# A change to a kernel

A Trainium2 kernel in raw Bass for eight cores. Each change is traced through the code before it is run; then its result is given, and at the end why.

## The inputs

From the reference program:

~~~python
D_MODEL = 1024
BATCH = 8
SEQ = 2048
DEPTH = 4
FOX_HEAD_DIM = 64
FOX_WIDTH = D_MODEL // 2
N_FOX_HEADS = FOX_WIDTH // FOX_HEAD_DIM
CONV_WIDTH = D_MODEL // 2
CONV_KERNEL = 3
N_MEM_HEADS = 4
MEM_HEAD_DIM = 128
MEM_WIDTH = N_MEM_HEADS * MEM_HEAD_DIM
MEM_TOKENS = 256
D_FF = -(-(8 * D_MODEL) // (3 * 256)) * 256
Q_BLOCK = 128
EPS = 1e-6
IN_SPLITS = (FOX_WIDTH, FOX_WIDTH, FOX_WIDTH, N_FOX_HEADS, CONV_WIDTH, CONV_WIDTH, CONV_WIDTH, D_MODEL, D_MODEL)
IN_WIDTH = sum(IN_SPLITS)
kernel_name = "fox_shortconv_gated_hybrid"
def setup_inputs(seed: int = 0) -> dict:
    key = jax.random.key(seed)
    ks = jax.random.split(key, 24)
    L, D = DEPTH, D_MODEL
    def w(k, shape, fan_in):
        return jax.random.normal(k, shape, jnp.float32) * (fan_in ** -0.5)
    def gain(k, shape):
        return 1.0 + 0.05 * jax.random.normal(k, shape, jnp.float32)
    return {
        "x": jax.random.normal(ks[0], (BATCH, SEQ, D), jnp.float32),
        "mem": jax.random.normal(ks[1], (BATCH, MEM_TOKENS, D), jnp.float32),
        "norm_mix": gain(ks[2], (L, D)),
        "w_in": w(ks[3], (L, D, IN_WIDTH), D),
        "b_f": 2.0 + 0.5 * jax.random.normal(ks[4], (L, N_FOX_HEADS), jnp.float32),
        "q_gain": gain(ks[5], (L, FOX_HEAD_DIM)),
        "k_gain": gain(ks[6], (L, FOX_HEAD_DIM)),
        "conv_w": w(ks[7], (L, CONV_KERNEL, CONV_WIDTH), CONV_KERNEL),
        "w_up_a": w(ks[8], (L, FOX_WIDTH, D), FOX_WIDTH),
        "w_up_b": w(ks[9], (L, CONV_WIDTH, D), CONV_WIDTH),
        "w_o": w(ks[10], (L, D, D), 2 * D),
        "norm_mem_q": gain(ks[11], (L, D)),
        "norm_mem_kv": gain(ks[12], (L, D)),
        "w_cq": w(ks[13], (L, D, MEM_WIDTH), D),
        "w_ckv": w(ks[14], (L, D, 2 * MEM_WIDTH), D),
        "cq_gain": gain(ks[15], (L, MEM_HEAD_DIM)),
        "ck_gain": gain(ks[16], (L, MEM_HEAD_DIM)),
        "w_co": w(ks[17], (L, MEM_WIDTH, D), MEM_WIDTH),
        "norm_ffn": gain(ks[18], (L, D)),
        "w_gu": w(ks[19], (L, D, 2 * D_FF), D),
        "w_down": w(ks[20], (L, D_FF, D), D_FF),
    }
~~~

## The kernel

This version passes the check below. Parts that the changes do not touch are left out, as marked.

~~~python
import numpy as np
import ml_dtypes
from contextlib import ExitStack
import concourse.bass as bass
import concourse.mybir as mybir
from concourse.bass_utils import run_bass_kernel_spmd
F32 = mybir.dt.float32
BF16 = mybir.dt.bfloat16
AF = mybir.ActivationFunctionType
ALU = mybir.AluOpType
D = 1024
T = 2048
DEPTH = 4
NB = 8
MEMT = 256
DFF = 2816
NCH = DFF // 128
EPS = 1e-6
ENGS = ("pe", "act", "dve", "pool", "sp")
class Res:
    __slots__ = ("w", "r", "tw", "tr", "live")
    def __init__(self):
        self.w = None
        self.r = {}
        self.tw = 0.0
        self.tr = 0.0
        self.live = None
# ... lines 28 to 37 left out
    def key(self):
        return self.dma_sem if self.dma_sem is not None else self.eng
class Sched:
    def __init__(self):
        self.all = []
        self.dma_keys = []
        self.last_dma = {}
        self.dma_eng = {}
# ... lines 46 to 76 left out
    def emit(self, nc, es, final_waits=()):
# ... lines 78 to 110 left out
        for e in ENGS:
            sems[e] = es.enter_context(nc.semaphore("sem_" + e))
        for k in self.dma_keys:
            sems[k] = es.enter_context(nc.semaphore("dsem_" + k))
# ... lines 115 to 122 left out
        block = es.enter_context(nc.Block())
# ... lines 124 to 140 left out
class Tile:
    __slots__ = ("ap", "lo", "hi", "rs", "name")
    def __init__(self, ap, lo, hi, name):
        self.ap = ap
        self.lo = lo
        self.hi = hi
        self.rs = lo + hi
        self.name = name
class Pool:
    def __init__(self, items):
        self.free = list(items)
    def get(self):
        best = min(self.free, key=lambda t: max(max(r.tw, r.tr) for r in t.rs))
        self.free.remove(best)
        return best
    def put(self, t):
        self.free.append(t)
    def t_avail(self):
        return min(max(max(r.tw, r.tr) for r in t.rs) for t in self.free)
class U:
    __slots__ = ("eng", "ev", "rd", "take", "space")
    def __init__(self, eng, ev=(), rd=(), take=(), space=()):
        self.eng = eng
        self.ev = ev
        self.rd = rd
        self.take = take
        self.space = space
class Thread:
    __slots__ = ("gen", "prio", "u", "name", "group", "slack")
# ... lines 170 to 176 left out
def flat(xs):
    out = []
    for x in xs:
        if isinstance(x, Res):
            out.append(x)
        elif isinstance(x, Tile):
            out.extend(x.rs)
        else:
            out.extend(flat(x))
    return out
def _host_consts():
    cb = np.zeros((128, 12 * 128), np.float32)
    cb[:64, 0:64] = 1.0 / 64
    cb[64:, 64:128] = 1.0 / 64
    cb[:, 128:256] = 1.0 / 128
    cb[:, 256:384] = 1.0 / 1024
    cb[:, 384:512] = 1.0
    for h in range(8):
        base = 64 if h % 2 == 0 else 0
        q0 = 512 + (h // 2) * 128 + base
        k0 = 512 + (4 + h // 2) * 128 + base
        for j, r in enumerate((h, 32 + h, 64 + h)):
            cb[r, q0 + j] = -1.0
            cb[r, k0 + 3 + j] = 1.0
        for j in range(3):
            cb[96, q0 + 3 + j] = 1.0
            cb[96, k0 + j] = 1.0
    return cb.astype(ml_dtypes.bfloat16)
PV_GMIX, PV_GMQ, PV_GMKV, PV_GFFN = 0, 32, 64, 96
PV_QG, PV_KG, PV_CQG, PV_CKG = 128, 132, 136, 140
PV_CONV = 144
PV_BF = 192
PV_N = 196
def _host_pvec(inp):
    pv = np.zeros((128, PV_N), np.float32)
    p = np.arange(128)
    for l in range(DEPTH):
        for k in range(8):
            pv[:, PV_GMIX + l * 8 + k] = inp["norm_mix"][l, k * 128 + p]
            pv[:, PV_GMQ + l * 8 + k] = inp["norm_mem_q"][l, k * 128 + p]
            pv[:, PV_GMKV + l * 8 + k] = inp["norm_mem_kv"][l, k * 128 + p]
            pv[:, PV_GFFN + l * 8 + k] = inp["norm_ffn"][l, k * 128 + p]
        pv[:, PV_QG + l] = inp["q_gain"][l, p % 64]
        pv[:, PV_KG + l] = inp["k_gain"][l, p % 64]
        pv[:, PV_CQG + l] = inp["cq_gain"][l, p]
        pv[:, PV_CKG + l] = inp["ck_gain"][l, p]
        for i in range(3):
            for c in range(4):
                pv[:, PV_CONV + (l * 3 + i) * 4 + c] = inp["conv_w"][l, i, c * 128 + p]
        for base in (0, 32, 64):
            pv[base:base + 8, PV_BF + l] = inp["b_f"][l]
    return pv
P_Q, P_K, P_V, P_Z, P_GB, P_GC, P_GA, P_GBM = 0, 4, 8, 12, 16, 20, 24, 32
P_UP, P_WO, P_CQ, P_CK, P_CV, P_CO = 40, 48, 56, 60, 64, 68
P_G, P_U, P_DN = 72, 94, 116
P_N = 140
PARTS = ((0, 7), (7, 7), (14, 8))
def _host_weights(inp):
    wp = np.zeros((DEPTH, P_N, 128, 8, 128), np.float32)
    wf = np.zeros((DEPTH, 128, 8, 96), np.float32)
    def put(l, p, w, k0=0):
        k = w.shape[0] // 128
        n = w.shape[1] // 128
        wp[l, p:p + n, :, k0:k0 + k, :] = w.reshape(k, 128, n, 128).transpose(2, 1, 0, 3)
    for l in range(DEPTH):
        wi = inp["w_in"][l]
        put(l, P_Q, wi[:, 0:512])
        put(l, P_K, wi[:, 512:1024])
        put(l, P_V, wi[:, 1024:1536])
        put(l, P_Z, wi[:, 1544:2056])
        put(l, P_GB, wi[:, 2056:2568])
        put(l, P_GC, wi[:, 2568:3080])
        put(l, P_GA, wi[:, 3080:4104])
        put(l, P_GBM, wi[:, 4104:5128])
        put(l, P_UP, inp["w_up_a"][l])
        put(l, P_UP, inp["w_up_b"][l], 4)
        put(l, P_WO, inp["w_o"][l])
        put(l, P_CQ, inp["w_cq"][l])
        put(l, P_CK, inp["w_ckv"][l])
        co = inp["w_co"][l].reshape(4, 128, 4, 2, 128)
        wp[l, P_CO:P_CO + 4] = co.transpose(2, 1, 3, 0, 4).reshape(4, 128, 8, 128)
        put(l, P_G, inp["w_gu"][l][:, :DFF])
        put(l, P_U, inp["w_gu"][l][:, DFF:])
        for i, (c0, n) in enumerate(PARTS):
            put(l, P_DN + 8 * i, inp["w_down"][l][c0 * 128:(c0 + n) * 128])
        fw = wi[:, 1536:1544].reshape(8, 128, 8).transpose(1, 0, 2)
        for base in (0, 32, 64):
            wf[l, :, :, base:base + 8] = fw
    return wp.reshape(DEPTH, P_N, 128, 1024), wf.reshape(DEPTH, 128, 768)
B_KV = 0
NKV = 8
KVB = 3584
B_MG = 0
B_CO = 16384
B_QM = 24576
B_Q = 28672
NQ = 3
B_AO = B_Q + NQ * 2048
B_XT = B_AO + 8192
B_KM = B_XT + 4096
B_VM = B_KM + 2048
B_AT = B_VM + 2048
NAT = 16
B_WS = B_AT + NAT * 1024
NWS = 6
B_WF = B_WS + NWS * 2048
NWF = 4
RB_BYTES = B_WF + NWF * 2048
GR = 512
FFN_US = 226.0
MIX_US = (290.0, 345.0)
PACE = 0.85
NS = 2.0
KV_AT = (2, 3, 4, 5)
def build(nl=DEPTH):
    nc = bass.Bass("TRN2", target_bir_lowering=False)
    x_d = nc.dram_tensor("x", [128, 4, 8, 512], F32, kind="ExternalInput").ap()
    mem_d = nc.dram_tensor("mem", [128, 4, 512], F32, kind="ExternalInput").ap()
    cbf_d = nc.dram_tensor("cbf", [128, 12 * 128], BF16, kind="ExternalInput").ap()
    pv_d = nc.dram_tensor("pvec", [128, PV_N], F32, kind="ExternalInput").ap()
    wp_d = nc.dram_tensor("wp", [DEPTH, P_N, 128, 1024], F32, kind="ExternalInput").ap()
    wf_d = nc.dram_tensor("wf", [DEPTH, 128, 768], F32, kind="ExternalInput").ap()
    out_d = nc.dram_tensor("out", [128, 4, 8, 512], F32, kind="ExternalOutput").ap()
    mn_d = nc.dram_tensor("memn", [128, 4, 512], F32).ap()
    kv_d = nc.dram_tensor("kvs", [4, 2, 128, KVB // 2], BF16).ap()
    es = ExitStack()
    with es:
        def sb(name, shape, dt):
            return es.enter_context(nc.sbuf_tensor(name, shape, dt))
        hT = sb("hT", [128, 4, 8, 512], F32)
        uT = sb("uT", [128, 4, 8, 512], BF16)
        RB = sb("RB", [128, RB_BYTES // 2], BF16)
        cbf = sb("cbf_s", [128, 12 * 128], BF16)
        pv = sb("pv_s", [128, PV_N], F32)
        pv2 = sb("pv2_s", [128, 16], F32)
        wfr = sb("wfr", [128, 8, 96], BF16)
        sm_t = sb("small", [128, 16], F32)
        cc_t = sb("ccar", [128, 8], F32)
        sq_t = [sb(f"sq{i}", [128, 512], BF16) for i in range(3)]
        f32_t = [sb(f"f32_{i}", [128, 514], F32) for i in range(6)]
        pt_t = [sb(f"pt{i}", [128, 512], BF16) for i in range(4)]
        ps_t = [es.enter_context(nc.psum_tensor(f"ps{i}", [128, 512], F32)) for i in range(8)]
        S = Sched()
        clk = {e: 0.0 for e in ENGS}
        def one(t, name):
            return Tile(t, [Res()], [Res()], name)
        banks = Pool([Tile(t, [Res()], [], f"ps{i}") for i, t in enumerate(ps_t)])
        sqp = Pool([one(t, f"sq{i}") for i, t in enumerate(sq_t)])
        f32p = Pool([one(t, f"f32_{i}") for i, t in enumerate(f32_t)])
        ptp = Pool([one(t, f"pt{i}") for i, t in enumerate(pt_t)])
        grl = [Res() for _ in range(RB_BYTES // GR)]
        grh = [Res() for _ in range(RB_BYTES // GR)]
        H = [[one(hT[:, tb, k, :], f"h{k}_{tb}") for tb in range(4)] for k in range(8)]
        UT = [[one(uT[:, tb, k, :], f"u{k}_{tb}") for tb in range(4)] for k in range(8)]
        r_const, r_pv2, r_wfr, r_carry, r_mn = Res(), Res(), Res(), Res(), [Res() for _ in range(4)]
        r_cc = [Res() for _ in range(4)]
        r_kvd = [[Res() for _ in range(2)] for _ in range(4)]
        BD64 = cbf[:, 0:128]
        ONES128 = cbf[:, 128:256]
        ONESD = cbf[:, 256:384]
        ONE1 = cbf[:, 384:512]
        EPSC = pv2[:, 12:13]
        def pcol(c):
            return pv[:, c:c + 1]
        fired = set()
        threads = []
        def fire(*name):
            fired.add(name)
        cur = [None]
        spent = {}
        def spawn(gen, prio, name="", group=None, slack=0.06):
            was = cur[0]
            th = Thread(gen, prio, name, group if group is not None else was.group if was else None, slack)
            step(th)
            cur[0] = was
        def step(th):
            cur[0] = th
            try:
                th.u = next(th.gen)
                if th not in threads:
                    threads.append(th)
            except StopIteration:
                if th in threads:
                    threads.remove(th)
        def prio(th):
# ... lines 362 to 367 left out
            return 0.5 if done < PACE * lead else th.prio
        def room(off, n):
            return all(r.live is None for r in grl[off // GR:(off + n) // GR])
        def start_of(u):
# ... lines 372 to 388 left out
        def run():
            while threads:
# ... lines 391 to 406 left out
                step(pick)
        def tile(off, nbytes, name, shape=None, dt=None):
            g = slice(off // GR, (off + nbytes + GR - 1) // GR)
            t = Tile(None, grl[g], grh[g], name)
            for r in t.rs:
                assert r.live is None, (name, r.live)
                r.live = name
            ap = RB[:, off // 2:(off + nbytes) // 2]
            t.ap = ap
            return t
        def drop(t):
            for r in t.rs:
                assert r.live == t.name, (t.name, r.live)
                r.live = None
# ... lines 421 to 435 left out
        LAT = {"pe": 0.25, "act": 0.1, "dve": 0.1, "pool": 0.1, "sp": 0.1}
        def A(eng, meth, reads, writes, n=512, **kw):
            rs, ws = flat(reads), flat(writes)
            t = clk[eng]
            for r in rs:
                t = max(t, r.tw)
            for w in ws:
                t = max(t, w.tw if eng != "pe" else 0.0, w.tr)
            o = S.op(eng, (meth, kw), reads=rs, writes=ws)
            end = t + span_of(eng, meth, n, kw)
            if eng == "pe" and cur[0] is not None and cur[0].group is not None:
                g = cur[0].group
                spent[g] = spent.get(g, 0.0) + span_of(eng, meth, n, kw)
            clk[eng] = end
            for r in rs:
                r.tr = max(r.tr, end)
            for w in ws:
                w.tw = end + LAT[eng]
                w.tr = 0.0
            return o
        def DMA(eng, key, reads, writes, mb=0.5, **kw):
            rs, ws = flat(reads), flat(writes)
            t = clk[eng]
            for r in rs:
                t = max(t, r.tw)
            for w in ws:
                t = max(t, w.tw, w.tr)
            o = S.op(eng, ("dma_start", kw), reads=rs, writes=ws, dma_sem=key)
            clk[eng] = t + 0.9
            clk["dma"] = max(clk.get("dma", 0.0), t) + mb * 5.0
            for r in rs:
                r.tr = max(r.tr, clk["dma"] + 2.0)
            for w in ws:
                w.tw = clk["dma"] + 2.0
                w.tr = 0.0
            return o
        def mm(bank, out, lhsT, rhs, start, stop, reads, n=512):
            A("pe", "matmul", reads, [bank], n=n, out=out, lhsT=lhsT, rhs=rhs, start=start, stop=stop)
        def proj(bank, w, wap, acts, nk):
            for k in range(nk):
                mm(bank, bank.ap[:, :], wap(k), acts[k].ap, k == 0, k == nk - 1, [w, acts[k]])
        def ln_exp(src, reads, dst, scale, bias=None, p=slice(0, 128), n=512):
            kw = {} if bias is None else {"bias": bias}
            rd = reads if bias is None else list(reads) + [r_pv2]
            A("act", "activation", rd, [dst], n=n, out=dst.ap[p, 0:n], in_=src, func=AF.Ln, **({"scale": 1.0} if bias is not None else {}), **kw)
            A("act", "activation", [dst], [dst], n=n, out=dst.ap[p, 0:n], in_=dst.ap[p, 0:n], func=AF.Exp, scale=scale)
        slots = {}
        def load(key, p, off, nb=2048):
            t = tile(off, nb, f"w{key}_{p}")
            DMA("pool", f"w{off}", [], [t], mb=0.4 * nb / 2048, out=t.ap, in_=wp_d[key[0], p][:, 0:nb // 2])
# ... lines 486 to 488 left out
        def W(key, p):
            t = slots[key, p]
            return t, (lambda k: t.ap[:, k, :])
        def unload(key, p):
            drop(slots.pop((key, p)))
        def ring(seq, base, n):
            for i, (key, p, nb) in enumerate(seq):
                off = base + (i % n) * 2048
                yield U("pool", space=[(off, 2048)])
                load(key, p, off, nb)
        def mix_panels(key):
            seq = []
            for pr in range(4):
                seq += [P_K + pr, P_Q + pr, P_V + pr]
            for c in range(4):
                seq += [P_GC + c, P_Z + c, P_GB + c]
            for m in range(8):
                seq += [P_GA + m, P_UP + m, P_GBM + m]
                if key[1] == 0 and m in KV_AT:
                    h = 2 * KV_AT.index(m)
                    seq += [P_CK + h, P_CK + h + 1] if h < 4 else [P_CV + h - 4, P_CV + h - 3]
            seq += [P_WO + m for m in range(8)] + [P_CQ + h for h in range(4)] + [P_CO + i for i in range(4)]
            return [(key, p, 2048) for p in seq]
# ... lines 512 to 519 left out
        def ffn_panels(key):
            seq = []
            for what, part, i in ffn_pieces():
                if what == "gu":
                    seq += [(key, P_G + i, 2048), (key, P_U + i, 2048)]
                else:
                    seq.append((key, P_DN + 8 * part + i, PARTS[part][1] * 256))
            return seq
# ... lines 528 to 549 left out
        def sigmoid(bank, t):
            A("act", "activation", [bank], [t], out=t.ap[:, 0:512], in_=bank.ap[:, :], func=AF.Exp, scale=-1.0)
            A("act", "activation", [t, r_pv2], [t], out=t.ap[:, 0:512], in_=t.ap[:, 0:512], func=AF.Ln, bias=pv2[:, 13:14], scale=1.0)
            A("act", "activation", [t], [t], out=t.ap[:, 0:512], in_=t.ap[:, 0:512], func=AF.Exp, scale=-1.0)
        def resid(bank, m, tb):
            A("dve", "tensor_tensor", [bank, H[m][tb]], [H[m][tb]], out=H[m][tb].ap, in0=bank.ap[:, :], in1=H[m][tb].ap, op=ALU.add)
            banks.put(bank)
        class Blocks:
            def __init__(self):
                self.held = set()
            @property
            def free(self):
                return [b for b in range(NKV) if b not in self.held and room(B_KV + b * KVB, KVB)]
            def when(self, b):
                g = slice((B_KV + b * KVB) // GR, (B_KV + (b + 1) * KVB) // GR)
                return max(max(r.tw, r.tr) for r in grl[g] + grh[g])
            def get(self):
                b = min(self.free, key=self.when)
                self.held.add(b)
                return b
            def t_avail(self):
                return min(self.when(b) for b in self.free)
        kvb = Blocks()
        ct = {}
        kt, qt, vt, ao, co, mg = {}, {}, {}, {}, {}, {}
        nq = [0]
        def f_path(key, tb, first):
            l = key[0]
            u = [UT[k][tb] for k in range(8)]
            if first:
                yield U("pool", space=[(B_XT, 2048)])
                if key[1] == 0:
                    DMA("pool", "wf", [], [r_wfr], mb=0.3, out=wfr[:, :, :], in_=wf_d[l])
                for b in range(2):
                    ct[b] = tile(B_XT + b * 1024, 1024, f"ct{key}_{b}")
                    A("dve", "memset", [], [ct[b].hi], ap=ct[b].ap[64:128, :], constant=1.0)
            yield U("pe", ev=[("u1", l, tb)] + ([] if first else [("ct", l, tb - 1)]), rd=u + [r_wfr], take=[(banks, 1), (f32p, 2)])
            fb, t, cf = banks.get(), f32p.get(), f32p.get()
            for k in range(8):
                mm(fb, fb.ap[0:96, :], wfr[:, k, :], u[k].ap, k == 0, k == 7, [r_wfr, u[k]])
            A("act", "activation", [fb, r_pv2], [t], out=t.ap[0:96, 0:512], in_=fb.ap[0:96, :], func=AF.Exp, bias=pv2[0:96, 8 + l:9 + l], scale=-1.0)
            A("act", "activation", [t, r_pv2], [t], out=t.ap[0:96, 0:512], in_=t.ap[0:96, 0:512], func=AF.Ln, bias=pv2[0:96, 13:14], scale=1.0)
            banks.put(fb)
            init = 0.0 if tb == 0 else sm_t[0:96, tb - 1:tb]
            c = ct[tb % 2]
            A("dve", "tensor_tensor_scan", [t, r_carry], [cf], out=cf.ap[0:96, 0:512], data0=t.ap[0:96, 0:512], data1=t.ap[0:96, 0:512],
              initial=init, op0=ALU.add, op1=ALU.max)
            A("dve", "tensor_copy", [cf], [r_carry], n=1, out=sm_t[0:96, tb:tb + 1], in_=cf.ap[0:96, 511:512])
            for p in (96, 64, 32):
                A("dve", "tensor_copy", [cf], [c], n=260, out=c.ap[0:p, :], in_=cf.ap[0:p, 0:512])
                if p > 32:
                    A("dve", "tensor_tensor", [cf, c], [cf], out=cf.ap[0:p, 0:512], in0=cf.ap[0:p, 0:512], in1=c.ap[0:p, :], op=ALU.subtract)
            f32p.put(t)
            f32p.put(cf)
            fire("ct", l, tb)
        def block(key, pr, tb):
            b = kvb.get()
            off = B_KV + b * KVB
            kt[key, pr, tb] = [tile(off + hh * 1024, 1024, f"k{key}_{pr}_{hh}_{tb}") for hh in range(2)]
            vt[key, pr, tb] = tile(off + 2048, 1536, f"v{key}_{pr}_{tb}")
            kvb.held.discard(b)
            return RB[:, off // 2:(off + KVB) // 2]
        def qkv(key, pr, tb):
            l = key[0]
            wk, wka = W(key, P_K + pr)
            wq, wqa = W(key, P_Q + pr)
            wv, wva = W(key, P_V + pr)
            u = [UT[k][tb] for k in range(8)]
            qs = nq[0] % NQ
            nq[0] += 1
            st = {}
            def part_a(which, w, wa, sq):
                pb = banks.get()
                proj(pb, w, wa, u, 8)
                A("act", "activation", [pb], [sq], out=sq.ap[:, :], in_=pb.ap[:, :], func=AF.Square)
                st[which] = (pb, sq)
            def part_b(which, gcol, tiles):
                pb, sq = st[which]
                msb, rstd = banks.get(), f32p.get()
                mm(msb, msb.ap[:, :], BD64, sq.ap[:, :], True, True, [sq, r_const])
                ln_exp(msb.ap[:, :], [msb], rstd, -0.5, bias=EPSC)
                for hh, t in enumerate(tiles):
                    p = slice(64 * hh, 64 * hh + 64)
                    A("dve", "scalar_tensor_tensor", [pb, rstd, r_const, r_pv2], [t.hi if hh else t.lo],
                      out=t.ap[p, :], in0=pb.ap[p, :], scalar=gcol[p, :], in1=rstd.ap[p, 0:512], op0=ALU.mult, op1=ALU.mult)
                for x in (pb, msb):
                    banks.put(x)
                sqp.put(sq)
                f32p.put(rstd)
            def aug(base, tiles):
                ab = banks.get()
                sel = cbf[:, base + pr * 128: base + (pr + 1) * 128]
                mm(ab, ab.ap[:, :], sel, ct[tb % 2].ap, True, True, [ct[tb % 2], r_const])
                for hh, t in enumerate(tiles):
                    p = slice(0, 64) if hh else slice(64, 128)
                    A("dve", "tensor_copy", [ab], [t.lo if hh else t.hi], out=t.ap[p, :], in_=ab.ap[p, :])
                banks.put(ab)
            yield U("pe", ev=[("u1", l, tb)], rd=u + [wk], take=[(banks, 1), (sqp, 2)])
            sqs = sqp.get(), sqp.get()
            part_a("k", wk, wka, sqs[0])
            yield U("pe", rd=[wq], take=[(banks, 1)])
            part_a("q", wq, wqa, sqs[1])
            yield U("pe", rd=[st["k"][1]], take=[(banks, 1), (f32p, 1), (kvb, 1)])
            whole = block(key, pr, tb)
            part_b("k", pcol(PV_KG + l), kt[key, pr, tb])
            qoff = B_Q + qs * 2048
            yield U("pe", rd=[st["q"][1]], take=[(banks, 1), (f32p, 1)], space=[(qoff, 2048)])
            qt[key, pr, tb] = [tile(qoff + hh * 1024, 1024, f"q{key}_{pr}_{hh}_{tb}") for hh in range(2)]
            part_b("q", pv2[:, l:l + 1], qt[key, pr, tb])
            yield U("pe", rd=[wv], take=[(banks, 1)])
            v = vt[key, pr, tb]
            v3 = v.ap.rearrange("p (i c) -> p i c", c=192)
            vb = banks.get()
            for ii in range(4):
                for k in range(8):
                    mm(vb, vb.ap[:, ii * 128:(ii + 1) * 128], u[k].ap[:, ii * 128:(ii + 1) * 128], wva(k), k == 0, k == 7, [wv, u[k]], n=128)
            vb3 = vb.ap[:, :].rearrange("p (a b) -> p a b", b=128)
            A("pool", "memset", [], [v], n=130, ap=v3[:, :, 64:128], constant=1.0)
            A("dve", "tensor_copy", [vb], [v], n=256, out=v3[:, :, 0:64], in_=vb3[:, :, 0:64])
            A("dve", "tensor_copy", [vb], [v], n=256, out=v3[:, :, 128:192], in_=vb3[:, :, 64:128])
            banks.put(vb)
            yield U("pe", ev=[("ct", l, tb)], rd=[ct[tb % 2]], take=[(banks, 1)])
            aug(512, qt[key, pr, tb])
            yield U("pe", rd=[ct[tb % 2]], take=[(banks, 1)])
            aug(1024, kt[key, pr, tb])
            fire("qkv", key, pr, tb)
            if tb < 2:
                DMA("sp", f"ks{pr}{tb}", kt[key, pr, tb] + [v], [r_kvd[pr][tb]], mb=0.4, out=kv_d[pr, tb], in_=whole)
        def qkv_all(key, after):
            l, hf = key
            for pr in range(4):
                if hf:
                    for tb in range(2):
                        yield U("sp", ev=after, take=[(kvb, 1)])
                        whole = block(key, pr, tb)
                        DMA("sp", f"kr{pr}{tb}", [r_kvd[pr][tb]], kt[key, pr, tb] + [vt[key, pr, tb]], mb=0.4, out=whole, in_=kv_d[pr, tb])
                        fire("qkv", key, pr, tb)
                for tb in (2 * hf, 2 * hf + 1):
                    yield U("pe", ev=after + [("w", key, P_K + pr), ("w", key, P_Q + pr), ("w", key, P_V + pr)])
                    yield from qkv(key, pr, tb)
                for p in (P_K, P_Q, P_V):
                    unload(key, p + pr)
            for b in range(2):
                drop(ct[b])
            fire("qkv", key)
        def att_s(key, queue):
            l, hf = key
            for pr in range(4):
                for j in (2 * hf, 2 * hf + 1):
                    for hh in range(2):
                        for i in range(4 * j + 3):
                            yield U("pe", ev=[("qkv", key, pr, j), ("qkv", key, pr, i // 4)], rd=lambda: [kt[key, pr, i // 4][hh], qt[key, pr, j][hh]], take=[(banks, 1), (ptp, 1)])
                            k_, q_ = kt[key, pr, i // 4][hh], qt[key, pr, j][hh]
                            sbk, pt = banks.get(), ptp.get()
                            cols = []
                            for i2 in ((i, i + 1) if i == 4 * j + 2 else (i,)):
                                c0 = 128 * max(i2 - 4 * j, 0)
                                at = cols[-1][2] + cols[-1][3] if cols else 0
                                cols.append((i2, c0, at, 512 - c0))
                            for i2, c0, at, n in cols:
                                ii = (i2 % 4) * 128
                                mm(sbk, sbk.ap[:, at:at + n], k_.ap[0:128, ii:ii + 128], q_.ap[0:128, c0:512], True, True, [k_, q_], n=n)
                            w = cols[-1][2] + cols[-1][3]
                            A("act", "activation", [sbk], [pt], n=w, out=pt.ap[:, 0:w], in_=sbk.ap[:, 0:w], func=AF.Exp)
                            for i2, c0, at, n in cols:
                                if i2 >= 4 * j:
                                    A("pool", "affine_select", [pt], [pt], n=128, out=pt.ap[:, at:at + 128], in_=pt.ap[:, at:at + 128], pattern=[[1, 128]],
                                      compare_op=ALU.is_ge, fill=0.0, base=0, channel_multiplier=-1)
                            banks.put(sbk)
                            for i2, c0, at, n in cols:
                                queue.append((pr, j, hh, i2, c0, n, pt, at, i2 == cols[-1][0]))
                                fire("s", key, pr, j, hh, i2)
                        drop(qt[key, pr, j][hh])
                for tb in range(2 * hf + 2):
                    for t in kt[key, pr, tb]:
                        drop(t)
        def att_pv(key, queue):
            l, hf = key
            for pr in range(4):
                for j in (2 * hf, 2 * hf + 1):
                    for hh in range(2):
                        ob = None
                        last = 4 * j + 3
                        vlo = 64 * hh
                        for i in range(last + 1):
                            ev = [("s", key, pr, j, hh, i)]
                            yield U("pe", ev=ev, rd=lambda: [queue[0][6]], take=[(banks, 1)] if ob is None else [])
                            _, _, _, _, c0, n, pt, at, done = queue.pop(0)
                            if ob is None:
                                ob = banks.get()
                            v = vt[key, pr, i // 4]
                            va = v.ap.rearrange("p (i c) -> p i c", c=192)[:, i % 4, vlo:vlo + 128]
                            mm(ob, ob.ap[:, c0:512], va, pt.ap[:, at:at + n], i == 0, i == last, [pt, v], n=n)
# ... lines 743 to 747 left out
            fire("att", key)
        def att_fin(key, pr, j, hh, ob):
            olo, dlo = (64, 0) if hh else (0, 64)
            off = B_AO + pr * 2048 + (j % 2) * 1024
# ... lines 752 to 805 left out
        def merge(key):
# ... lines 807 to 837 left out
            for tb in tbs:
                for c in range(4):
                    drop(ao[key, c, tb])
                    drop(co[key, c, tb])
            fire("mrg", key)
        def w_o(key):
            l, hf = key
            yield U("pe", ev=[("mrg", key)])
            kvb.held |= {6, 7}
            tbs = (2 * hf, 2 * hf + 1)
            for m in range(8):
# ... lines 849 to 856 left out
            for tb in tbs:
                for k in range(8):
                    drop(mg[key, k, tb])
                fire("h1", l, tb)
            fire("wo", key)
        kv = {}
        def mem_norm():
            parts = []
            for i in range(4):
                yield U("sp", take=[(f32p, 1)])
                t = f32p.get()
                DMA("sp", f"m{i}", [], [t], mb=0.25, out=t.ap[:, 0:512], in_=mem_d[:, i, :])
                parts.append(t)
            bank = None
            for k in range(8):
                t = parts[k // 2]
                src = t.ap[:, (k % 2) * 256:(k % 2) * 256 + 256]
                yield U("act", rd=[t], take=[(sqp, 1)])
                sq = sqp.get()
                A("act", "activation", [t], [sq], n=256, out=sq.ap[:, 0:256], in_=src, func=AF.Square)
                yield U("pe", rd=[sq], take=[(banks, 1)] if bank is None else [])
                if bank is None:
                    bank = banks.get()
                mm(bank, bank.ap[:, 0:256], ONESD, sq.ap[:, 0:256], k == 0, k == 7, [sq, r_const], n=256)
                sqp.put(sq)
            yield U("act", rd=[bank], take=[(f32p, 1)])
            rstd = f32p.get()
            ln_exp(bank.ap[:, 0:256], [bank], rstd, -0.5, bias=EPSC, n=256)
            banks.put(bank)
            for i in range(4):
                t = parts[i]
                yield U("dve", rd=[rstd])
                for c in range(2):
                    sl = slice(c * 256, c * 256 + 256)
                    A("dve", "tensor_tensor", [t, rstd], [t], n=256, out=t.ap[:, sl], in0=t.ap[:, sl], in1=rstd.ap[:, 0:256], op=ALU.mult)
                yield U("sp", rd=[t])
                DMA("sp", f"n{i}", [t], [r_mn[i]], mb=0.25, out=mn_d[:, i, :], in_=t.ap[:, 0:512])
                f32p.put(t)
            f32p.put(rstd)
            fire("memn")
        def mem_kv(l):
            mt = []
# ... lines 899 to 945 left out
            def __init__(self, n):
                self.free = list(range(n))
            def get(self):
                return self.free.pop(0)
            def put(self, x):
                self.free.append(x)
            def t_avail(self):
                return 0.0
# ... lines 954 to 1000 left out
        def mem_half(key):
            l, hf = key
            tbs = (2 * hf, 2 * hf + 1)
            yield U("pe", ev=[("wo", key), ("u2", l, tbs[0])], space=[(B_AO, 8192), (B_QM, 4096)])
            om = {tb: [tile(B_AO + (tb % 2) * 4096 + h * 1024, 1024, f"om{key}_{tb}_{h}") for h in range(4)] for tb in tbs}
            for h in range(4):
                for tb in tbs:
                    yield U("pe", ev=[("u2", l, tb), ("w", key, P_CQ + h)])
                    spawn(mem_att(key, tb, h, om[tb]), 2.5, "ma")
            for m in range(8):
                for tb in tbs:
                    yield U("pe", ev=[("om", l, tb, h) for h in range(4)] + [("w", key, P_CO + m // 2)], rd=lambda: om[tb] + [slots[key, P_CO + m // 2]], take=[(banks, 1)])
                    w, wa = W(key, P_CO + m // 2)
                    b = banks.get()
                    proj(b, w, lambda k: wa((m % 2) * 4 + k), om[tb], 4)
                    resid(b, m, tb)
                if m % 2:
                    unload(key, P_CO + m // 2)
            for tb in tbs:
                for t in om[tb]:
                    drop(t)
                fire("h2", l, tb)
            if hf:
                for t in kv["k"] + kv["v"]:
                    drop(t)
            kvb.held -= {6, 7}
            fire("mem", key)
        class Places:
            def __init__(self):
                self.held = set()
            @property
            def free(self):
                return [i for i in range(NAT) if i not in self.held]
            def get(self):
                i = min(self.free, key=lambda i: max(grl[(B_AT + i * 1024) // GR].tr, grl[(B_AT + i * 1024) // GR].tw))
                self.held.add(i)
                return i
            def t_avail(self):
                return min(grl[(B_AT + i * 1024) // GR].tr for i in self.free)
# ... lines 1040 to 1094 left out
        def store(tb, m):
            yield U("sp", rd=[H[m][tb]])
            stores[m] = (DMA("sp", f"o{m}", [H[m][tb]], [], mb=0.25, out=out_d[:, tb, m, :], in_=hT[:, tb, m, :]))
        def mixer(key, before):
            l, hf = key
            tbs = (2 * hf, 2 * hf + 1)
            yield U("pe", ev=[("att", before)] if before else [])
            queue = []
            after = [("wo", before)] if before else []
            for tb in tbs:
                spawn(norm_T(l, tb, PV_GMIX + l * 8, [("h3", l - 1, tb)], "u1"), -0.6 + 0.1 * tb, "n1", slack=NS)
            def fp():
                yield U("pe", ev=after + [("qkv", before)] if before else [])
                for i, tb in enumerate(tbs):
                    yield from f_path(key, tb, i == 0)
            spawn(fp(), 2.5, "f")
            spawn(qkv_all(key, after), 3, "qkv")
            spawn(att_s(key, queue), 1, "s")
            spawn(att_pv(key, queue), 0, "pv")
            fire("cgo", key)
            spawn(conv(key), 6, "conv")
            if hf == 0:
                spawn(mem_kv(l), 5, "kv")
            spawn(merge(key), 7, "merge")
            spawn(w_o(key), 4, "wo")
            for tb in tbs:
                spawn(norm_T(l, tb, PV_GMQ + l * 8, [("h1", l, tb)], "u2"), -0.6 + 0.1 * tb, "n2", slack=NS)
                spawn(norm_T(l, tb, PV_GFFN + l * 8, [("h2", l, tb)], "u3"), -0.6 + 0.1 * tb, "n3", slack=NS)
            spawn(mem_half(key), 3, "mem")
            spawn(ffn(key), 8, "ffn", group=("ffn", key))
        DMA("act", "cc", [], [r_const], mb=0.2, out=cbf[:, :], in_=cbf_d[:, :])
        DMA("act", "cp", [], [r_pv2], mb=0.05, out=pv[:, :], in_=pv_d[:, :])
        for k in range(0, 8, 2):
            DMA("sp", f"x0_{k}", [], [H[k][0], H[k + 1][0]], mb=0.25, out=hT[:, 0, k:k + 2, :], in_=x_d[:, 0, k:k + 2, :])
        for tb in range(1, 4):
            DMA("sp", f"x{tb}", [], [H[k][tb] for k in range(8)], mb=1.0, out=hT[:, tb, :, :], in_=x_d[:, tb, :, :])
        for tb in range(4):
            fire("h3", -1, tb)
        A("dve", "tensor_scalar", [r_pv2], [r_pv2], n=4, out=pv2[:, 0:4], in0=pv[:, PV_QG:PV_QG + 4], scalar1=0.125, scalar2=None, op0=ALU.mult)
        A("dve", "tensor_scalar", [r_pv2], [r_pv2], n=4, out=pv2[:, 4:8], in0=pv[:, PV_CQG:PV_CQG + 4], scalar1=float(128 ** -0.5), scalar2=None, op0=ALU.mult)
        A("dve", "tensor_scalar", [r_pv2], [r_pv2], n=4, out=pv2[:, 8:12], in0=pv[:, PV_BF:PV_BF + 4], scalar1=-1.0, scalar2=None, op0=ALU.mult)
        A("dve", "memset", [], [r_pv2], n=1, ap=pv2[:, 12:13], constant=EPS)
        A("dve", "memset", [r_const], [r_pv2, r_const], n=1, ap=pv2[:, 13:14], constant=1.0)
        keys = [(l, hf) for l in range(nl) for hf in range(2)]
        spawn(ring([x for key in keys for x in mix_panels(key)], B_WS, NWS), -1, "ring")
        spawn(ring([x for key in keys for x in ffn_panels(key)], B_WF, NWF), -1, "fring")
        spawn(mem_norm(), 5, "mn")
        for i, key in enumerate(keys):
            spawn(mixer(key, keys[i - 1] if i else None), -2, "mixer", group=("mix", key))
        run()
        build.clock = dict(clk)
        S.emit(nc, es, final_waits=[stores[m] for m in range(8)])
    return nc
def make_in_maps(inputs):
    cbf = _host_consts()
    pvec = _host_pvec(inputs)
    wp, wf = _host_weights(inputs)
    x = np.asarray(inputs["x"], dtype=np.float32)
    mem = np.asarray(inputs["mem"], dtype=np.float32)
    maps = []
    for b in range(x.shape[0]):
        xt = x[b].reshape(4, 512, 8, 128).transpose(3, 0, 2, 1)
        mt = mem[b].reshape(MEMT, 8, 128).transpose(2, 1, 0).reshape(128, 4, 512)
        maps.append({"x": np.ascontiguousarray(xt), "mem": np.ascontiguousarray(mt), "cbf": cbf, "pvec": pvec, "wp": wp, "wf": wf})
    return maps
def kernel(**inputs):
    inputs = {k: np.asarray(v) for k, v in inputs.items()}
    nc = build()
    maps = make_in_maps(inputs)
    res = run_bass_kernel_spmd(nc, maps, core_ids=list(range(NB)))
    out = [np.asarray(r["out"], dtype=np.float32).transpose(1, 3, 2, 0).reshape(T, D) for r in res.results]
    return np.stack(out, axis=0)
~~~

## The check

Each version is built for the chip and then run in the instruction-level simulator with its race detector on. The run must end, and the outputs must be finite and agree with the reference within bounds. A version can fail by a data race, a semaphore race, a deadlock, NaN or inf, wrong values, a read of memory that it has not written, or a refusal by the build. The simulator fills memory that was never written with NaN and refuses most reads of bytes that still belong to an earlier tile.

## Change 1, to the kernel above

~~~diff
--- before.py
+++ after.py
@@ -185,22 +185,12 @@
             out.extend(flat(x))
     return out
 def _host_consts():
-    cb = np.zeros((128, 12 * 128), np.float32)
+    cb = np.zeros((128, 4 * 128), np.float32)
     cb[:64, 0:64] = 1.0 / 64
     cb[64:, 64:128] = 1.0 / 64
     cb[:, 128:256] = 1.0 / 128
     cb[:, 256:384] = 1.0 / 1024
     cb[:, 384:512] = 1.0
-    for h in range(8):
-        base = 64 if h % 2 == 0 else 0
-        q0 = 512 + (h // 2) * 128 + base
-        k0 = 512 + (4 + h // 2) * 128 + base
-        for j, r in enumerate((h, 32 + h, 64 + h)):
-            cb[r, q0 + j] = -1.0
-            cb[r, k0 + 3 + j] = 1.0
-        for j in range(3):
-            cb[96, q0 + 3 + j] = 1.0
-            cb[96, k0 + j] = 1.0
     return cb.astype(ml_dtypes.bfloat16)
 PV_GMIX, PV_GMQ, PV_GMKV, PV_GFFN = 0, 32, 64, 96
 PV_QG, PV_KG, PV_CQG, PV_CKG = 128, 132, 136, 140
@@ -292,13 +282,15 @@
     nc = bass.Bass("TRN2", target_bir_lowering=False)
     x_d = nc.dram_tensor("x", [128, 4, 8, 512], F32, kind="ExternalInput").ap()
     mem_d = nc.dram_tensor("mem", [128, 4, 512], F32, kind="ExternalInput").ap()
-    cbf_d = nc.dram_tensor("cbf", [128, 12 * 128], BF16, kind="ExternalInput").ap()
+    cbf_d = nc.dram_tensor("cbf", [128, 4 * 128], BF16, kind="ExternalInput").ap()
     pv_d = nc.dram_tensor("pvec", [128, PV_N], F32, kind="ExternalInput").ap()
     wp_d = nc.dram_tensor("wp", [DEPTH, P_N, 128, 1024], F32, kind="ExternalInput").ap()
     wf_d = nc.dram_tensor("wf", [DEPTH, 128, 768], F32, kind="ExternalInput").ap()
     out_d = nc.dram_tensor("out", [128, 4, 8, 512], F32, kind="ExternalOutput").ap()
     mn_d = nc.dram_tensor("memn", [128, 4, 512], F32).ap()
     kv_d = nc.dram_tensor("kvs", [4, 2, 128, KVB // 2], BF16).ap()
+    one_d = nc.dram_tensor("ones", [8, 8, 3, 512], BF16, kind="ExternalInput").ap()
+    ag_d = nc.dram_tensor("aug", [4, 2, 8, 6, 512], BF16).ap()
     es = ExitStack()
     with es:
         def sb(name, shape, dt):
@@ -306,7 +298,7 @@
         hT = sb("hT", [128, 4, 8, 512], F32)
         uT = sb("uT", [128, 4, 8, 512], BF16)
         RB = sb("RB", [128, RB_BYTES // 2], BF16)
-        cbf = sb("cbf_s", [128, 12 * 128], BF16)
+        cbf = sb("cbf_s", [128, 4 * 128], BF16)
         pv = sb("pv_s", [128, PV_N], F32)
         pv2 = sb("pv2_s", [128, 16], F32)
         wfr = sb("wfr", [128, 8, 96], BF16)
@@ -329,6 +321,7 @@
         H = [[one(hT[:, tb, k, :], f"h{k}_{tb}") for tb in range(4)] for k in range(8)]
         UT = [[one(uT[:, tb, k, :], f"u{k}_{tb}") for tb in range(4)] for k in range(8)]
         r_const, r_pv2, r_wfr, r_carry, r_mn = Res(), Res(), Res(), Res(), [Res() for _ in range(4)]
+        r_ag = [[Res() for _ in range(2)] for _ in range(4)]
         r_cc = [Res() for _ in range(4)]
         r_kvd = [[Res() for _ in range(2)] for _ in range(4)]
         BD64 = cbf[:, 0:128]
@@ -577,12 +570,11 @@
             l = key[0]
             u = [UT[k][tb] for k in range(8)]
             if first:
-                yield U("pool", space=[(B_XT, 2048)])
+                yield U("pool", space=[(B_XT, 4096)])
                 if key[1] == 0:
                     DMA("pool", "wf", [], [r_wfr], mb=0.3, out=wfr[:, :, :], in_=wf_d[l])
                 for b in range(2):
-                    ct[b] = tile(B_XT + b * 1024, 1024, f"ct{key}_{b}")
-                    A("dve", "memset", [], [ct[b].hi], ap=ct[b].ap[64:128, :], constant=1.0)
+                    ct[b] = tile(B_XT + b * 2048, 2048, f"ct{key}_{b}")
             yield U("pe", ev=[("u1", l, tb)] + ([] if first else [("ct", l, tb - 1)]), rd=u + [r_wfr], take=[(banks, 1), (f32p, 2)])
             fb, t, cf = banks.get(), f32p.get(), f32p.get()
             for k in range(8):
@@ -596,11 +588,16 @@
               initial=init, op0=ALU.add, op1=ALU.max)
             A("dve", "tensor_copy", [cf], [r_carry], n=1, out=sm_t[0:96, tb:tb + 1], in_=cf.ap[0:96, 511:512])
             for p in (96, 64, 32):
-                A("dve", "tensor_copy", [cf], [c], n=260, out=c.ap[0:p, :], in_=cf.ap[0:p, 0:512])
+                A("dve", "tensor_copy", [cf], [c], n=260, out=c.ap[0:p, 0:512], in_=cf.ap[0:p, 0:512])
                 if p > 32:
-                    A("dve", "tensor_tensor", [cf, c], [cf], out=cf.ap[0:p, 0:512], in0=cf.ap[0:p, 0:512], in1=c.ap[0:p, :], op=ALU.subtract)
+                    A("dve", "tensor_tensor", [cf, c], [cf], out=cf.ap[0:p, 0:512], in0=cf.ap[0:p, 0:512], in1=c.ap[0:p, 0:512], op=ALU.subtract)
             f32p.put(t)
             f32p.put(cf)
+            A("dve", "tensor_scalar", [c], [c], n=130, out=c.ap[0:96, 512:1024], in0=c.ap[0:96, 0:512], scalar1=-1.0, scalar2=None, op0=ALU.mult)
+            for j in range(3):
+                for kq, lo in ((0, 0), (1, 512)):
+                    DMA("sp", f"aw{kq}{tb}", [c], [r_ag[tb][kq]], mb=0.02, out=ag_d[tb, kq, :, 3 * (1 - kq) + j, :], in_=c.ap[32 * j:32 * j + 8, lo:lo + 512])
+            drop(c)
             fire("ct", l, tb)
         def block(key, pr, tb):
             b = kvb.get()
@@ -608,7 +605,10 @@
             kt[key, pr, tb] = [tile(off + hh * 1024, 1024, f"k{key}_{pr}_{hh}_{tb}") for hh in range(2)]
             vt[key, pr, tb] = tile(off + 2048, 1536, f"v{key}_{pr}_{tb}")
             kvb.held.discard(b)
-            return RB[:, off // 2:(off + KVB) // 2]
+            return off
+        def kv_parts(off, pr, tb):
+            return ((RB[0:70, off // 2:off // 2 + 1024], kv_d[pr, tb][0:70, 0:1024]),
+                    (RB[:, off // 2 + 1024:(off + KVB) // 2], kv_d[pr, tb][:, 1024:KVB // 2]))
         def qkv(key, pr, tb):
             l = key[0]
             wk, wka = W(key, P_K + pr)
@@ -630,31 +630,28 @@
                 ln_exp(msb.ap[:, :], [msb], rstd, -0.5, bias=EPSC)
                 for hh, t in enumerate(tiles):
                     p = slice(64 * hh, 64 * hh + 64)
-                    A("dve", "scalar_tensor_tensor", [pb, rstd, r_const, r_pv2], [t.hi if hh else t.lo],
-                      out=t.ap[p, :], in0=pb.ap[p, :], scalar=gcol[p, :], in1=rstd.ap[p, 0:512], op0=ALU.mult, op1=ALU.mult)
+                    A("dve", "scalar_tensor_tensor", [pb, rstd, r_const, r_pv2], [t.lo],
+                      out=t.ap[0:64, :], in0=pb.ap[p, :], scalar=gcol[p, :], in1=rstd.ap[p, 0:512], op0=ALU.mult, op1=ALU.mult)
                 for x in (pb, msb):
                     banks.put(x)
                 sqp.put(sq)
                 f32p.put(rstd)
-            def aug(base, tiles):
-                ab = banks.get()
-                sel = cbf[:, base + pr * 128: base + (pr + 1) * 128]
-                mm(ab, ab.ap[:, :], sel, ct[tb % 2].ap, True, True, [ct[tb % 2], r_const])
-                for hh, t in enumerate(tiles):
-                    p = slice(0, 64) if hh else slice(64, 128)
-                    A("dve", "tensor_copy", [ab], [t.lo if hh else t.hi], out=t.ap[p, :], in_=ab.ap[p, :])
-                banks.put(ab)
+            def aug(kq, k, tiles, off):
+                to = RB[64:70, off // 2:off // 2 + 1024].rearrange("p (h n) -> p h n", n=512)
+                DMA("sp", k, [r_ag[tb][kq]], [t.hi for t in tiles], mb=0.03, out=to, in_=ag_d[tb, kq, 2 * pr:2 * pr + 2].rearrange("h r n -> r h n"))
             yield U("pe", ev=[("u1", l, tb)], rd=u + [wk], take=[(banks, 1), (sqp, 2)])
             sqs = sqp.get(), sqp.get()
             part_a("k", wk, wka, sqs[0])
             yield U("pe", rd=[wq], take=[(banks, 1)])
             part_a("q", wq, wqa, sqs[1])
-            yield U("pe", rd=[st["k"][1]], take=[(banks, 1), (f32p, 1), (kvb, 1)])
-            whole = block(key, pr, tb)
+            yield U("pe", ev=[("ct", l, tb)], rd=[st["k"][1]], take=[(banks, 1), (f32p, 1), (kvb, 1)])
+            off = block(key, pr, tb)
+            aug(0, f"ak{off}", kt[key, pr, tb], off)
             part_b("k", pcol(PV_KG + l), kt[key, pr, tb])
             qoff = B_Q + qs * 2048
             yield U("pe", rd=[st["q"][1]], take=[(banks, 1), (f32p, 1)], space=[(qoff, 2048)])
             qt[key, pr, tb] = [tile(qoff + hh * 1024, 1024, f"q{key}_{pr}_{hh}_{tb}") for hh in range(2)]
+            aug(1, f"aq{qs}", qt[key, pr, tb], qoff)
             part_b("q", pv2[:, l:l + 1], qt[key, pr, tb])
             yield U("pe", rd=[wv], take=[(banks, 1)])
             v = vt[key, pr, tb]
@@ -668,29 +665,25 @@
             A("dve", "tensor_copy", [vb], [v], n=256, out=v3[:, :, 0:64], in_=vb3[:, :, 0:64])
             A("dve", "tensor_copy", [vb], [v], n=256, out=v3[:, :, 128:192], in_=vb3[:, :, 64:128])
             banks.put(vb)
-            yield U("pe", ev=[("ct", l, tb)], rd=[ct[tb % 2]], take=[(banks, 1)])
-            aug(512, qt[key, pr, tb])
-            yield U("pe", rd=[ct[tb % 2]], take=[(banks, 1)])
-            aug(1024, kt[key, pr, tb])
             fire("qkv", key, pr, tb)
             if tb < 2:
-                DMA("sp", f"ks{pr}{tb}", kt[key, pr, tb] + [v], [r_kvd[pr][tb]], mb=0.4, out=kv_d[pr, tb], in_=whole)
+                for here, there in kv_parts(off, pr, tb):
+                    DMA("sp", f"ks{pr}{tb}", kt[key, pr, tb] + [v], [r_kvd[pr][tb]], mb=0.2, out=there, in_=here)
         def qkv_all(key, after):
             l, hf = key
             for pr in range(4):
                 if hf:
                     for tb in range(2):
                         yield U("sp", ev=after, take=[(kvb, 1)])
-                        whole = block(key, pr, tb)
-                        DMA("sp", f"kr{pr}{tb}", [r_kvd[pr][tb]], kt[key, pr, tb] + [vt[key, pr, tb]], mb=0.4, out=whole, in_=kv_d[pr, tb])
+                        off = block(key, pr, tb)
+                        for here, there in kv_parts(off, pr, tb):
+                            DMA("sp", f"kr{pr}{tb}", [r_kvd[pr][tb]], kt[key, pr, tb] + [vt[key, pr, tb]], mb=0.2, out=here, in_=there)
                         fire("qkv", key, pr, tb)
                 for tb in (2 * hf, 2 * hf + 1):
                     yield U("pe", ev=after + [("w", key, P_K + pr), ("w", key, P_Q + pr), ("w", key, P_V + pr)])
                     yield from qkv(key, pr, tb)
                 for p in (P_K, P_Q, P_V):
                     unload(key, p + pr)
-            for b in range(2):
-                drop(ct[b])
             fire("qkv", key)
         def att_s(key, queue):
             l, hf = key
@@ -708,7 +701,7 @@
                                 cols.append((i2, c0, at, 512 - c0))
                             for i2, c0, at, n in cols:
                                 ii = (i2 % 4) * 128
-                                mm(sbk, sbk.ap[:, at:at + n], k_.ap[0:128, ii:ii + 128], q_.ap[0:128, c0:512], True, True, [k_, q_], n=n)
+                                mm(sbk, sbk.ap[:, at:at + n], k_.ap[0:70, ii:ii + 128], q_.ap[0:70, c0:512], True, True, [k_, q_], n=n)
                             w = cols[-1][2] + cols[-1][3]
                             A("act", "activation", [sbk], [pt], n=w, out=pt.ap[:, 0:w], in_=sbk.ap[:, 0:w], func=AF.Exp)
                             for i2, c0, at, n in cols:
@@ -863,7 +856,7 @@
         def mem_norm():
             parts = []
             for i in range(4):
-                yield U("sp", take=[(f32p, 1)])
+                yield U("sp", ev=[("mem0",), ("qkv", (0, 0), 2, 1)], take=[(f32p, 1)])
                 t = f32p.get()
                 DMA("sp", f"m{i}", [], [t], mb=0.25, out=t.ap[:, 0:512], in_=mem_d[:, i, :])
                 parts.append(t)
@@ -1123,13 +1116,21 @@
             spawn(mem_half(key), 3, "mem")
             spawn(ffn(key), 8, "ffn", group=("ffn", key))
         DMA("act", "cc", [], [r_const], mb=0.2, out=cbf[:, :], in_=cbf_d[:, :])
+        for tb in range(4):
+            for kq in range(2):
+                DMA("sp", "ao", [], [r_ag[tb][kq]], mb=0.01, out=ag_d[tb, kq][:, 3 * kq:3 * kq + 3, :], in_=one_d[2 * tb + kq])
         DMA("act", "cp", [], [r_pv2], mb=0.05, out=pv[:, :], in_=pv_d[:, :])
         for k in range(0, 8, 2):
             DMA("sp", f"x0_{k}", [], [H[k][0], H[k + 1][0]], mb=0.25, out=hT[:, 0, k:k + 2, :], in_=x_d[:, 0, k:k + 2, :])
-        for tb in range(1, 4):
-            DMA("sp", f"x{tb}", [], [H[k][tb] for k in range(8)], mb=1.0, out=hT[:, tb, :, :], in_=x_d[:, tb, :, :])
-        for tb in range(4):
-            fire("h3", -1, tb)
+        fire("h3", -1, 0)
+        def x_load():
+            for tb in range(1, 4):
+                yield U("sp", ev=[("u1", 0, tb - 1) if tb < 3 else ("qkv", (0, 0), 1, 1)])
+                last = UT[7][tb - 1] if tb < 3 else vt[(0, 0), 1, 1]
+                DMA("sp", f"x{tb}", [last], [H[k][tb] for k in range(8)], mb=1.0, out=hT[:, tb, :, :], in_=x_d[:, tb, :, :])
+                fire("h3", -1, tb)
+                if tb == 1:
+                    fire("mem0")
         A("dve", "tensor_scalar", [r_pv2], [r_pv2], n=4, out=pv2[:, 0:4], in0=pv[:, PV_QG:PV_QG + 4], scalar1=0.125, scalar2=None, op0=ALU.mult)
         A("dve", "tensor_scalar", [r_pv2], [r_pv2], n=4, out=pv2[:, 4:8], in0=pv[:, PV_CQG:PV_CQG + 4], scalar1=float(128 ** -0.5), scalar2=None, op0=ALU.mult)
         A("dve", "tensor_scalar", [r_pv2], [r_pv2], n=4, out=pv2[:, 8:12], in0=pv[:, PV_BF:PV_BF + 4], scalar1=-1.0, scalar2=None, op0=ALU.mult)
@@ -1138,6 +1139,7 @@
         keys = [(l, hf) for l in range(nl) for hf in range(2)]
         spawn(ring([x for key in keys for x in mix_panels(key)], B_WS, NWS), -1, "ring")
         spawn(ring([x for key in keys for x in ffn_panels(key)], B_WF, NWF), -1, "fring")
+        spawn(x_load(), -1, "x")
         spawn(mem_norm(), 5, "mn")
         for i, key in enumerate(keys):
             spawn(mixer(key, keys[i - 1] if i else None), -2, "mixer", group=("mix", key))
@@ -1148,6 +1150,7 @@
 def make_in_maps(inputs):
     cbf = _host_consts()
     pvec = _host_pvec(inputs)
+    ones = np.ones((8, 8, 3, 512), ml_dtypes.bfloat16)
     wp, wf = _host_weights(inputs)
     x = np.asarray(inputs["x"], dtype=np.float32)
     mem = np.asarray(inputs["mem"], dtype=np.float32)
@@ -1155,7 +1158,7 @@
     for b in range(x.shape[0]):
         xt = x[b].reshape(4, 512, 8, 128).transpose(3, 0, 2, 1)
         mt = mem[b].reshape(MEMT, 8, 128).transpose(2, 1, 0).reshape(128, 4, 512)
-        maps.append({"x": np.ascontiguousarray(xt), "mem": np.ascontiguousarray(mt), "cbf": cbf, "pvec": pvec, "wp": wp, "wf": wf})
+        maps.append({"x": np.ascontiguousarray(xt), "mem": np.ascontiguousarray(mt), "cbf": cbf, "ones": ones, "pvec": pvec, "wp": wp, "wf": wf})
     return maps
 def kernel(**inputs):
     inputs = {k: np.asarray(v) for k, v in inputs.items()}
~~~

### Trace

**1. The diff in order.**
- `_host_consts`, `cbf_d`, `cbf`: 12 blocks of 128 become 4; the selector columns from 512 go.
- New DRAM: `one_d` [8,8,3,512] and `ag_d` [4,2,8,6,512]. New `r_ag[tb][kq]`.
- `f_path`: `ct[b]` grows to 2048 B at B_XT, no memset, a negated copy in columns 512:1024, six DMAs keyed `aw{kq}{tb}`, `drop(c)`.
- `block` returns `off`; `kv_parts` splits each spill or reload in two (`ks`, `kr`).
- `part_b` writes both heads to partitions 0:64. `aug` becomes a DMA into 64:70 (`ak{off}`, `aq{qs}`), and the k stage waits for `ct`.
- The `qkv_all` drops go; score matmuls contract 70 rows.
- `mem_norm` and x loads wait on events; eight `ao` DMAs; `ones` enters the input maps.

**2. Constants.** Is a removed column still used? BD64, ONES128, ONESD and ONE1 end at 512. The only printed readers above it were `aug(512…)` and `aug(1024…)`, both replaced. Host, DRAM and SBUF shapes are all 4*128. SBUF shrinks by 2048 B per partition.

**3. Row contents of `ag_d`.** The old selector gave Q rows 0..2 = -c and rows 3..5 = 1; K had rows 0..2 = 1 and rows 3..5 = +c. New, kq=0: `ao` writes `3*kq:3*kq+3` = 0:3 with ones, and `aw` writes `3*(1-0)+j` = 3,4,5 from lo=0, which is +c. For kq=1, ones go to 3:6 and rows 0,1,2 come from lo=512, which is -c. The signs and pairing match. Source rows `32*j:32*j+8` are the three bf16 pieces: p=96, 64, 32 leave the coarse piece in 64:96, the residual in 32:64, the last in 0:32. Heads are rows 0..7 of each, as `_host_weights` fills wf. Negating bf16 is exact.

**4. Shapes of the new DMAs.** `c.ap` has 1024 elements, so 512:1024 is inside. `one_d[2*tb+kq]` is [8,3,512], equal to its destination; the last index is 7. In `aug`, `to` is [6,2,512] and the source `[2,6,512]` rearranged is [6,2,512]; pr=3 reads heads 6:8. On the SBUF side partitions are dim 0, and h steps 512 elements inside the row, which lands exactly on the second 1024 B tile. For block 7, off=25088 ends at 28672 = B_Q. For qs=2, qoff is 32768 and the tiles end at B_AO=34816.

**5. Are all 70 contracted rows written before the matmul?** Rows 0:64 come from `part_b` under `t.lo`, rows 64:70 from `aug` under `t.hi`. The matmul lists `[k_, q_]`, hence both lists. Rows 70:128 may hold stale bytes, but `k_.ap[0:70…]` and `q_.ap[0:70…]` never touch them.

**6. The odd head.** `in0=pb.ap[64:128]`, rstd and gcol at 64, out at 0:64. There is one PSUM tensor and one SBUF tensor, with an SBUF scalar in the same quadrant, so the two-SBUF-input hazard does not arise. The removed `aug` already copied into 0:64, but from 0:64; here input and output start differently. The Trainium skill (VectorE) models an instruction whose start quadrant differs from an earlier instruction's as held, not as illegal, and gives no rule between an instruction's input start and its own output start. Heads 0 and 1 go to separate tiles, so nothing is overwritten.

**7. Spill and reload.** K part: 1024 elements on 70 rows; V part: 1024:1792 = 768 elements = 1536 B on 128 rows. Store and reload cover the same ranges, and nothing reads rows 70+. The store reads `kt` including `.hi`, so it depends on the `aug` DMA. The two DMAs of a pair share a key; can a wait for the first be met by the second? Both name the same write Res, so a later user depends on the second and waits for the count of both.

**8. `aw` keys.** The three j for kq=0, tb=0 all write `r_ag[0][0]`, and j=0 depends on `ao`. `aug` depends on j=2. That `aug` depends on the last of the three matters because the Trainium skill (DMA) says two DMAs in flight sharing one semaphore let a partial count pass. Whether `op` keeps a dependency between equal keys is in lines left out.

**9. `ao`.** Eight DMAs share one key and write eight different Res, so no data dependency orders them. `aw00` needs count 16 of a semaphore that reaches 128. Is that a race? It is if `op` lets them all be in flight. `Sched.__init__` holds `last_dma` and `dma_eng` per key, which suggests chaining a DMA behind the previous one of its key. The unchanged `o{m}` key also stores different tb with no write Res. The body is left out, so this stays open without being shown to fail.

**10. Reuse across layers.** Does `f_path` of layer 1, tb 0 overwrite `ag_d` before layer 0 has read it? `fp` waits for `("qkv", before)`, so all `aug` calls were emitted earlier, and `r_ag` carries their reads. Ones rows are never rewritten.

**11. `ct` lifetime.** Key (0,0): `space=[(B_XT, 4096)]` ends at B_XT+4096 = B_KM. Two tiles are allotted; tile 0 drops after tb 0, tile 1 after tb 1. The DMAs list `[c]` as a read, so a later user of those granules has the dependency; `drop` changes only `live`. The final drops in `qkv_all` are removed, so there is no double drop.

**12. Build-time starvation from the earlier `ct` wait.** `qkv` now holds 2 of 8 banks and 2 of 3 sq buffers while waiting. For tb=0, `f_path` needs u1 of tb 0, which `qkv` has already awaited, one bank and two f32. For tb=1 it needs ct 0 and u1 of tb 1, both upstream of `qkv` at tb 1. Printed code shows no cycle; `norm_T` holdings are unseen.

**13. Deferred loads.** `x1` waits for ("u1",0,0), needing only x0. `x2` waits for ("u1",0,1), which needs x1. `x3` waits for `("qkv",(0,0),1,1)`, whose firing follows creation of `vt[(0,0),1,1]`; that needs only tb 0 and 1. `fire("mem0")` stores `("mem0",)`, the name awaited. `mem_norm` then waits for pr 2, tb 1, which takes nothing from memory K/V; panels P_CK come after the QKV panels in the ring. It holds 4 of 6 f32 buffers, then one for rstd. `f_path` and `part_b` return theirs within the unit. `conv` and `att_fin` are left out.

**14. Hardware waits.** Every instruction is emitted after what it depends on, so SP's longer in-order queue cannot form a cycle. New keys: 8 aw, 8 ak, 3 aq, 1 ao = 20.

**15. Weighing.** Contents, shapes, lifetimes and names close. The riskiest new access is `aug`'s read of `ag_d`, closed by `[r_ag[tb][kq]]` with the writes of step 8. The remaining risk is first the shared `ao` semaphore, then f32 starvation; both hang on unseen lines. A pass is the forecast.

Verdict before the run: it passes the check (chance of passing: 76 in 100).

### Result

The version failed with a semaphore race.

~~~text
SemaphoreRace: SP (I-48389) waits for semaphore $106 dsem_ao >= 16, which can be met by SP (I-48374) (incremented it to 16) and also by SP (I-48381) (incremented it to 128): on hardware the wait may pass after either.
~~~

## Trying a fix

Step 9 found this: `dsem_ao` ($106) serves eight unordered DMAs, so the SP wait (I-48389) for 16 can be met by I-48374, or after I-48381 takes the count to 128. Each `r_ag[tb][kq]` needs its own key; the other printed shared keys with intermediate waits are chained by resources.

~~~diff
--- before.py
+++ after.py
@@ -1119,5 +1119,5 @@
         for tb in range(4):
             for kq in range(2):
-                DMA("sp", "ao", [], [r_ag[tb][kq]], mb=0.01, out=ag_d[tb, kq][:, 3 * kq:3 * kq + 3, :], in_=one_d[2 * tb + kq])
+                DMA("sp", f"ao{kq}{tb}", [], [r_ag[tb][kq]], mb=0.01, out=ag_d[tb, kq][:, 3 * kq:3 * kq + 3, :], in_=one_d[2 * tb + kq])
         DMA("act", "cp", [], [r_pv2], mb=0.05, out=pv[:, :], in_=pv_d[:, :])
         for k in range(0, 8, 2):
~~~

Each ones DMA then has a semaphore that only it raises, from 0 to 16, so a wait for 16 names one completion. Keys rise by seven, and the change's new keys from 20 to 27, likely within the 256 on the core, of which some are reserved. The `aw`, `ak`, `aq`, `ks` and `kr` reuses are ordered if `op` keeps their resource dependencies. The remaining risk is a second fault behind the first; a pass is likelier. Chance of passing: 84 in 100.

The patched version passed the check.

The run confirms the cure: with `f"ao{kq}{tb}"` each wait for 16 has one DMA behind it, and the eight may still be in flight together. The patch gives up only seven more semaphores. Separate keys are not the only cure, although the try says that each `r_ag[tb][kq]` needs its own: chaining the eight DMAs behind one another would also order the increments, at the cost of their overlap. That `op` keeps resource dependencies between DMAs of one key, on which the forecast rests for `aw`, `ak`, `aq`, `ks` and `kr`, is a guess at left-out lines. The patched version was not run on a chip.

## Why change 1 failed

The rule, for DMAs that share a semaphore: an increment that a wait did not count is safe only when ordered after the wait, or after the increments that it counted. The Trainium skill (DMA) gives the basis: each leading dimension is 8, so the sequencer posts at least 8 at once and two issues can reach 16. The wait can then pass before the ones rows that it stands for have landed. Before the change the ones came from the `aug` matmul: row 96 of the selector in `cbf`, loaded once under `"cc"`, times the row of `ct` that the `memset` had set to 1.0.

The trace in hindsight. Step 9 went wrong in its weighing. It computed the fault, "`aw00` needs count 16 of a semaphore that reaches 128", then left it open because `last_dma` and `dma_eng` "suggests chaining a DMA behind the previous one of its key". Dictionary names say nothing about an emitted wait. The body of `op` is left out, but no printed line orders the eight DMAs, and the forecast should not have assumed the order.

Its remark that `o{m}` stores different tb with no write Res is true, but it is no evidence that the shared `ao` key is safe. Those stores are awaited through `final_waits=[stores[m] for m in range(8)]`, the last DMA of each key, so that wait asks for the key's total and no smaller count.

Step 8 quoted the right hazard but only for `aw`, whose three DMAs do share a Res. Step 15 then called the `aug` read closed by those writes, although the first of them rests on the raced `ao` wait. The f32 starvation it named as a remaining risk involves the same lines in the patched version, which ran to the end.

To carry over. When several DMAs share a semaphore key, check, for each wait for less than the key's total, that every increment it does not count is ordered after that wait or after the increments that it counts; different destinations under one key give no such order.
